# A change to a kernel

A Trainium2 kernel in Tile. Each change is traced through the code before it is run; then its result is given, and at the end why.

## The inputs

From the reference program:

~~~python
D_MODEL = 1024
BATCH = 1
SEQ = 1024
DEPTH = 1
D_MIX = D_MODEL
D_HYENA = D_MIX // 2
D_ATTN = D_MIX - D_HYENA
HEAD_DIM = 64
N_Q_HEADS = D_ATTN // HEAD_DIM
N_KV_HEADS = N_Q_HEADS // 4
GQA_GROUP = N_Q_HEADS // N_KV_HEADS
WINDOW = 128
BLOCK = 128
ROPE_THETA = 10000.0
HYENA_ORDER = 2
SHORT_CONV = 3
FILTER_EMB = 33
FILTER_HIDDEN = 64
N_DIRS = 2
DECAY_TARGET = 1e-2
FAST_DECAY_PCT = 0.3
SLOW_DECAY_PCT = 1.5
EPS = 1e-6
N_HY_PROJ = (HYENA_ORDER + 1) * D_HYENA
D_KV = N_KV_HEADS * HEAD_DIM
D_IN = N_HY_PROJ + D_HYENA + D_ATTN + 2 * D_KV + D_ATTN
kernel_name = "hymba_hyena_swa_hybrid_encoder"
F32 = jnp.float32
_drawn_inputs = setup_inputs
def setup_inputs(seed: int = 0) -> dict:
    key = jax.random.key(seed)
    ks = jax.random.split(key, 24)
    nrm = lambda k, shape, s: jax.random.normal(k, shape, F32) * s
    return {
        'x': nrm(ks[0], (BATCH, SEQ, D_MODEL), 1.0),
        'norm_g': 1.0 + nrm(ks[1], (DEPTH, D_MODEL), 0.02),
        'w_in': nrm(ks[2], (DEPTH, D_MODEL, D_IN), D_MODEL ** -0.5),
        'conv_w': nrm(ks[3], (DEPTH, SHORT_CONV, N_HY_PROJ), SHORT_CONV ** -0.5),
        'conv_b': nrm(ks[4], (DEPTH, N_HY_PROJ), 0.01),
        'filt_w1': nrm(ks[5], (DEPTH, FILTER_EMB, FILTER_HIDDEN), FILTER_EMB ** -0.5),
        'filt_b1': nrm(ks[6], (DEPTH, FILTER_HIDDEN), 0.1),
        'filt_w2': nrm(ks[7], (DEPTH, FILTER_HIDDEN, FILTER_HIDDEN), FILTER_HIDDEN ** -0.5),
        'filt_b2': nrm(ks[8], (DEPTH, FILTER_HIDDEN), 0.1),
        'filt_w3': nrm(ks[9], (DEPTH, FILTER_HIDDEN, FILTER_HIDDEN), FILTER_HIDDEN ** -0.5),
        'filt_b3': nrm(ks[10], (DEPTH, FILTER_HIDDEN), 0.1),
        'filt_w4': nrm(ks[11], (DEPTH, FILTER_HIDDEN, HYENA_ORDER * N_DIRS * D_HYENA), FILTER_HIDDEN ** -0.5),
        'filt_sin_freq': 1.0 + nrm(ks[12], (DEPTH, FILTER_HIDDEN), 0.02),
        'hyena_bias': nrm(ks[13], (DEPTH, HYENA_ORDER, D_HYENA), 1.0),
        'q_norm_g': 1.0 + nrm(ks[14], (DEPTH, HEAD_DIM), 0.02),
        'k_norm_g': 1.0 + nrm(ks[15], (DEPTH, HEAD_DIM), 0.02),
        'attn_sink': nrm(ks[16], (DEPTH, N_Q_HEADS), 0.5),
        'hy_out_norm_g': 1.0 + nrm(ks[17], (DEPTH, D_HYENA), 0.02),
        'attn_out_norm_g': 1.0 + nrm(ks[18], (DEPTH, D_ATTN), 0.02),
        'w_out': nrm(ks[19], (DEPTH, D_MIX, D_MODEL), D_MIX ** -0.5),
    }
def setup_inputs(seed=0):
    import zlib
    import numpy as np
    out = dict(_drawn_inputs(seed))
    spreads = {}
    factors = {'filt_sin_freq': 4.912,
     'q_norm_g': 8.0,
     'k_norm_g': 8.0,
     'attn_sink': 8.0,
     'hy_out_norm_g': 35.867,
     'attn_out_norm_g': 34.316,
     'conv_b': 4.243}
    for name, (base, spread) in spreads.items():
        noise = np.random.default_rng([zlib.crc32(name.encode()), seed]).standard_normal(out[name].shape)
        drawn = base * np.exp(spread * noise) if base else spread * noise
        out[name] = __import__('jax').numpy.asarray(drawn.astype(out[name].dtype))
    for name, factor in factors.items():
        out[name] = (out[name] * factor).astype(out[name].dtype)
    return out
~~~

## The kernel

This version passes the check below.

~~~python
import math
from contextlib import ExitStack
import numpy as np
import concourse.bass as bass
import concourse.tile as tile
from concourse import mybir
F32 = mybir.dt.float32
F32R = mybir.dt.float32r
BF16 = mybir.dt.bfloat16
I32 = mybir.dt.int32
AF = mybir.ActivationFunctionType
ALU = mybir.AluOpType
AX = mybir.AxisListType
PSUM = bass.MemoryType.PSUM
DRAM = bass.MemoryType.DRAM
P = 128
S = 1024
DM = 1024
R8 = 8
CH = 128
NEG = -1.0e30
EPS = 1e-6
NG, NF, NM, NT = 3, 3, 2, 1
PREP, LAG = 1, 10
XL, WR, SHARE0 = 2, 2, 6
SHARE = (1.1, 1.1, 1.1, 1.1)
RT = math.sqrt(0.5)
TWO_PI_A = 6.28125
TWO_PI_B = 2.0 * math.pi - 6.28125
MAGIC = 12582912.0
def view(ap, off, dims):
    return bass.AP(
        tensor=ap.tensor, offset=ap.offset + off, ap=[list(ap.ap[0])] + [list(d) for d in dims]
    )
class Kernel:
    def __init__(self, tc, a, out, dbg=None):
        self.tc, self.nc, self.a, self.out = tc, tc.nc, a, out
        self.dbg = dbg or {}
        self.n = 0
    def dump(self, name, ap):
        if name in self.dbg:
            self.nc.sync.dma_start(self.dbg[name], ap)
    def nm(self, s):
        self.n += 1
        return f"{s}_{self.n}"
    def rsqrt(self, pool, ssq, n, inv_n, steps=None):
        nc = self.nc
        v = pool.tile([P, n], F32, tag=f"rsv{n}", name=self.nm("rsv"))
        vh = pool.tile([P, n], F32, tag=f"rsh{n}", name=self.nm("rsh"))
        t = pool.tile([P, n], F32, tag=f"rst{n}", name=self.nm("rst"))
        y = pool.tile([P, n], F32, tag=f"rsy{n}", name=self.nm("rsy"))
        V = nc.vector
        ops = [
            lambda: V.tensor_scalar(out=v, in0=ssq, scalar1=inv_n, scalar2=EPS, op0=ALU.mult, op1=ALU.add),
            lambda: V.tensor_scalar(
                out=vh, in0=ssq, scalar1=-0.5 * inv_n, scalar2=-0.5 * EPS, op0=ALU.mult, op1=ALU.add
            ),
            lambda: V.tensor_scalar(
                out=y.bitcast(I32), in0=v.bitcast(I32), scalar1=-0.5, scalar2=float(0x5F3759DF),
                op0=ALU.mult, op1=ALU.add,
            ),
        ]
        if n == 1:
            newton = [lambda: V.tensor_scalar(out=t, in0=y, scalar1=y, scalar2=vh, op0=ALU.mult, op1=ALU.mult)]
        else:
            newton = [
                lambda: V.tensor_tensor(out=t, in0=y, in1=y, op=ALU.mult),
                lambda: V.tensor_tensor(out=t, in0=t, in1=vh, op=ALU.mult),
            ]
        newton.append(lambda: V.scalar_tensor_tensor(out=y, in0=t, scalar=1.5, in1=y, op0=ALU.add, op1=ALU.mult))
        ops += 3 * newton
        if steps is None:
            for f in ops:
                f()
        else:
            steps += ops
        return y
    def constants(self, cp):
        nc, a = self.nc, self.a
        self.ident = cp.tile([P, P], F32, name="ident")
        nc.sync.dma_start(self.ident, a["ident"])
        self.identr = cp.tile([P, P], F32R, name="identr")
        nc.scalar.copy(self.identr, self.ident)
        self.identb = cp.tile([P, P], BF16, name="identb")
        nc.scalar.copy(self.identb, self.ident)
        self.conv_w = cp.tile([P, 12, 3], F32, name="conv_w")
        nc.sync.dma_start(self.conv_w, a["conv_w"])
        self.conv_b = cp.tile([P, 12], F32, name="conv_b")
        nc.sync.dma_start(self.conv_b, a["conv_b"])
        self.gn = cp.tile([P, 8], F32, name="gn")
        nc.sync.dma_start(self.gn, a["out_g"])
        self.gx = cp.tile([P, 8], F32, name="gx")
        nc.scalar.dma_start(self.gx, a["norm_g"])
        self.ones = cp.tile([P, P], F32, name="ones")
        nc.vector.memset(self.ones, 1.0)
        self.zssq = cp.tile([P, 4, 8], F32, name="zssq")
    def load_x(self, xp):
        self.xt = []
        for h in range(2):
            xt = xp.tile([P, 8, 512], F32, tag="x", name=self.nm("x"), bufs=2)
            for k in range(0, 8, 2):
                self.nc.sync.dma_start(xt[:, k : k + 2], self.a["x_t"][h][:, k : k + 2])
            self.xt.append(xt)
    def prepare_x(self, h, xp, ps):
        nc = self.nc
        V = nc.vector
        xt = self.xt[h]
        acc = xp.tile([P, 512], F32, tag="xa", name=self.nm("xa"))
        for k in range(8):
            sq = xp.tile([P, 512], F32, tag="xsq", name=self.nm("xsq"), bufs=3)
            if k == 0:
                nc.scalar.activation(acc, xt[:, k], AF.Square)
            else:
                nc.scalar.activation(sq, xt[:, k], AF.Square)
                V.tensor_tensor(out=acc, in0=acc, in1=sq, op=ALU.add)
        pt = ps.tile([P, 4, 2], F32, tag="g", name=self.nm("xss"))
        for t in range(4):
            nc.tensor.matmul(
                pt[:, t, 0:1], acc[:, t * P : (t + 1) * P], self.ones[:, 0:1], start=True, stop=True
            )
        rstd = self.rsqrt(xp, pt[:, :, 0:1].rearrange("p a b -> p (a b)"), 4, 1.0 / DM)
        row = ps.tile([P, 512], F32, tag="g", name=self.nm("xr"))
        for t in range(4):
            dg = xp.tile([P, P], F32, tag="dg", name=self.nm("dg"), bufs=2)
            V.tensor_scalar(out=dg, in0=self.ident, scalar1=rstd[:, t : t + 1], scalar2=None, op0=ALU.mult)
            nc.tensor.matmul(row[:, t * P : (t + 1) * P], self.ones, dg, start=True, stop=True)
        sl = slice(512 * h, 512 * h + 512)
        for k in range(8):
            V.scalar_tensor_tensor(
                out=xt[:, k], in0=xt[:, k], scalar=self.gx[:, k : k + 1], in1=row, op0=ALU.mult, op1=ALU.mult
            )
            hi = self.h_hi[:, k, sl]
            nc.scalar.copy(hi, xt[:, k])
            e = nc.gpsimd if k % XL == XL - 1 else V
            e.tensor_tensor(out=self.h_lo[:, k, sl], in0=xt[:, k], in1=hi.bitcast(F32), op=ALU.subtract)
    def project(self, ct, evac):
        nc = self.nc
        raw = self.wp.tile([P, 8, P], F32, tag="wraw", name=self.nm("wraw"))
        nc.sync.dma_start(raw, self.a["w_in"][ct])
        hi = self.wp.tile([P, 8, P], F32R, tag="whi", name=self.nm("whi"))
        lo = self.wp.tile([P, 8, P], F32R, tag="wlo", name=self.nm("wlo"))
        nc.scalar.copy(hi, raw)
        self.wlo_engine.tensor_tensor(out=lo, in0=raw, in1=hi.bitcast(F32), op=ALU.subtract)
        for h in range(2):
            pt = self.pj.tile([P, 512], F32, tag="proj", name=self.nm("proj"))
            sl = slice(512 * h, 512 * h + 512)
            for k in range(8):
                nc.tensor.matmul(pt, hi[:, k], self.h_hi[:, k, sl], start=k == 0, stop=False)
                nc.tensor.matmul(pt, hi[:, k], self.h_lo[:, k, sl], start=False, stop=False)
                nc.tensor.matmul(pt, lo[:, k], self.h_hi[:, k, sl], start=False, stop=k == 7)
            evac(h, pt)
            yield 5.2
    def hyena_tile(self, n, s, sp, ps):
        nc = self.nc
        ct = 4 * n + s
        raw = sp.tile([P, S], F32, tag="raw", name=self.nm("hraw"))
        sc = sp.tile([P, S], F32, tag="sc", name=self.nm("hsc"))
        def evac(h, pt):
            nc.scalar.copy(raw[:, 512 * h : 512 * h + 512], pt)
        yield from self.project(ct, evac)
        w = self.conv_w
        nc.gpsimd.tensor_scalar(
            out=sc, in0=raw, scalar1=w[:, ct, 1:2], scalar2=self.conv_b[:, ct : ct + 1],
            op0=ALU.mult, op1=ALU.add,
        )
        for o, i, j in ((slice(1, S), slice(0, S - 1), 0), (slice(0, S - 1), slice(1, S), 2)):
            nc.vector.scalar_tensor_tensor(
                out=sc[:, o], in0=raw[:, i], scalar=w[:, ct, j : j + 1], in1=sc[:, o],
                op0=ALU.mult, op1=ALU.add,
            )
        taps = sc.rearrange("p (b a) -> p a b", a=8)
        u = raw.rearrange("p (a c) -> p a c", a=8)
        for h in range(2):
            pt = ps.tile([P, 4, P], F32, tag="g", name=self.nm("uT"))
            for k in range(4):
                t = 4 * h + k
                nc.tensor.transpose(pt[:, k, :], taps[:, t], self.ident)
            nc.scalar.copy(u[:, 4 * h : 4 * h + 4, :], pt)
        nc.sync.dma_start(self.hy[n, s], u)
    def gate_tile(self, c, sp):
        nc = self.nc
        raw = sp.tile([P, S], F32, tag="raw", name=self.nm("graw"))
        def evac(h, pt):
            nc.scalar.activation(raw[:, 512 * h : 512 * h + 512], pt, AF.Silu)
        yield from self.project((12 if c < 4 else 18) + c, evac)
        nc.scalar.mul(raw, raw, self.gn[:, c : c + 1])
        nc.sync.dma_start(self.gt[:, c], raw)
    def rope_table(self, qk, ap):
        nc, a = self.nc, self.a
        gq = ap.tile([P, 2, 64], F32, tag="gq", name=self.nm("gq"), bufs=2)
        nc.scalar.dma_start(gq, a["qk_g"][qk].partition_broadcast(P))
        tab = ap.tile([P, 2, 8, 64], F32, tag="tab", name=self.nm("tab"), bufs=2)
        nc.scalar.dma_start(tab, a["rope"])
        for cs in range(2):
            nc.vector.tensor_tensor(
                out=tab[:, cs], in0=tab[:, cs], in1=view(gq[:, cs], 0, [[0, 8], [1, 64]]), op=ALU.mult
            )
        return tab
    def pair_weights(self, p, ap):
        nc = self.nc
        hi = ap.tile([P, 2, 8, P], F32R, tag="phi", name=self.nm("phi"))
        lo = ap.tile([P, 2, 8, P], F32R, tag="plo", name=self.nm("plo"))
        for c in range(2):
            raw = self.wp.tile([P, 8, P], F32, tag="wraw", name=self.nm("praw"))
            nc.sync.dma_start(raw, self.a["w_in"][16 + 2 * p + c])
            nc.scalar.copy(hi[:, c], raw)
            self.wlo_engine.tensor_tensor(out=lo[:, c], in0=raw, in1=hi[:, c].bitcast(F32), op=ALU.subtract)
        return hi, lo
    def qkv_half(self, p, w, tab, half, sp, ap):
        nc = self.nc
        V = nc.vector
        hi, lo = w
        raw = sp.tile([P, S], F32, tag="raw", name=self.nm("qraw"))
        for n in range(2):
            pt = self.pj.tile([P, 2, 2, P], F32, tag="proj", name=self.nm("qkv"))
            for b in range(2):
                j = 4 * half + 2 * n + b
                tok = slice(j * P, (j + 1) * P)
                for k in range(8):
                    hh, hl = self.h_hi[:, k, tok], self.h_lo[:, k, tok]
                    nc.tensor.matmul(pt[:, b], hh, hi[:, :, k], start=k == 0, stop=False)
                    nc.tensor.matmul(pt[:, b], hh, lo[:, :, k], start=False, stop=False)
                    nc.tensor.matmul(pt[:, b], hl, hi[:, :, k], start=False, stop=k == 7)
            nc.scalar.copy(raw[:, 512 * n : 512 * n + 512], pt.rearrange("p a b c -> p (a b c)"))
            yield 5.2
        nh = 4 if p < 2 else 2
        x = raw.rearrange("p (j h d) -> p j h d", j=4, h=4)[:, :, 0:nh]
        m = sp.tile([P, S], F32, tag="sc", name=self.nm("qm"))
        m = view(m, 0, [[nh * 64, 4], [64, nh], [1, 64]])
        nc.scalar.activation(m, x, AF.Square)
        ssq = ap.tile([P, 4 * nh], F32, tag=f"qssq{nh}", name=self.nm("qssq"))
        V.tensor_reduce(out=ssq, in_=view(m, 0, [[64, 4 * nh], [1, 64]]), axis=AX.X, op=ALU.add)
        r = self.rsqrt(ap, ssq, 4 * nh, 1.0 / 64)
        if p < 2:
            V.tensor_scalar(out=r, in0=r, scalar1=0.125, scalar2=None, op0=ALU.mult)
        V.tensor_tensor(out=x, in0=x, in1=view(r[:], 0, [[nh, 4], [1, nh], [0, 64]]), op=ALU.mult)
        tab = tab[:, :, 4 * half : 4 * half + 4]
        for d in range(2):
            V.tensor_tensor(
                out=m[:, :, :, 32 * d : 32 * d + 32], in0=x[:, :, :, 32 - 32 * d : 64 - 32 * d],
                in1=view(tab[:, 1], 32 * d, [[64, 4], [0, nh], [1, 32]]), op=ALU.mult,
            )
        V.tensor_tensor(out=x, in0=x, in1=view(tab[:, 0], 0, [[64, 4], [0, nh], [1, 64]]), op=ALU.mult)
        V.tensor_tensor(out=x, in0=x, in1=m, op=ALU.add)
        dst = self.qd[4 * half : 4 * half + 4, :, 256 * p : 256 * p + 256].rearrange("j r c -> r j c")
        nc.sync.dma_start(dst, raw.rearrange("p (j c) -> p j c", j=4))
        yield 0.0
    def filter_mlp(self, mp, keep, ps):
        nc, a = self.nc, self.a
        zT = mp.tile([66, 512], F32, name="zT")
        nc.scalar.dma_start(zT, a["zT"])
        w1 = mp.tile([66, P], F32, name="w1")
        w23 = mp.tile([P, 2, P], F32, name="w23")
        nc.vector.memset(w1, 0.0)
        nc.vector.memset(w23, 0.0)
        fb = mp.tile([P, 4], F32, name="fb")
        for h in range(2):
            r = slice(64 * h, 64 * h + 64)
            nc.scalar.dma_start(w1[33 * h : 33 * h + 33, r], a["filt_w1"])
            nc.scalar.dma_start(w23[r, 0, r], a["filt_w2"])
            nc.scalar.dma_start(w23[r, 1, r], a["filt_w3"])
            nc.scalar.dma_start(fb[r, :], a["filt_b"])
        V = nc.vector
        h = None
        for l in range(3):
            pt = ps.tile([P, 512], F32, tag="g", name=self.nm("mlp"))
            if l == 0:
                nc.tensor.matmul(pt, w1, zT, start=True, stop=True)
            else:
                nc.tensor.matmul(pt, w23[:, l - 1, :], h, start=True, stop=True)
            y = mp.tile([P, 512], F32, tag="my", name=self.nm("my"))
            k = mp.tile([P, 512], F32, tag="mk", name=self.nm("mk"))
            V.tensor_scalar(
                out=y, in0=pt, scalar1=fb[:, l : l + 1], scalar2=fb[:, 3:4], op0=ALU.add, op1=ALU.mult
            )
            V.tensor_scalar(
                out=k, in0=y, scalar1=1.0 / (2.0 * math.pi), scalar2=MAGIC, op0=ALU.mult, op1=ALU.add
            )
            V.tensor_scalar(out=k, in0=k, scalar1=-MAGIC, scalar2=None, op0=ALU.add)
            V.scalar_tensor_tensor(out=y, in0=k, scalar=-TWO_PI_A, in1=y, op0=ALU.mult, op1=ALU.add)
            V.scalar_tensor_tensor(out=y, in0=k, scalar=-TWO_PI_B, in1=y, op0=ALU.mult, op1=ALU.add)
            V.tensor_scalar(
                out=y, in0=y, scalar1=3.1415925, scalar2=-3.1415925, op0=ALU.min, op1=ALU.max
            )
            h = mp.tile([P, 512], F32, tag="mh", name=self.nm("mh"), bufs=2)
            nc.scalar.activation(h, y, AF.Sin)
        hh = keep.tile([P, S], F32R, name="hh")
        hl = keep.tile([64, S], F32R, name="hl")
        self.hh, self.hl = hh, hl
        for n in range(2):
            cols, src = slice(512 * n, 512 * n + 512), h[64 * n : 64 * n + 64]
            for k in range(2):
                nc.scalar.copy(hh[64 * k : 64 * k + 64, cols], src)
            own = hh[64 * n : 64 * n + 64, cols]
            V.tensor_tensor(out=hl[:, cols], in0=src, in1=own.bitcast(F32), op=ALU.subtract)
        self.h3 = h
    def filter_weights(self, mp, keep, ps):
        nc, a = self.nc, self.a
        V = nc.vector
        h = self.h3
        w4 = mp.tile([64, 2, 2, 4, CH], F32, name="w4")
        nc.scalar.dma_start(w4, a["filt_w4"].rearrange("h (o d s c) -> h o d s c", o=2, d=2, s=4))
        wd = mp.tile([64, 2, 4, 2, CH], F32, name="wd")
        for o in range(2):
            for d, op in ((0, ALU.add), (1, ALU.subtract)):
                V.tensor_tensor(out=wd[:, o, :, d, :], in0=w4[:, o, 0], in1=w4[:, o, 1], op=op)
        self.wf = keep.tile([P, 2, 4, 2, CH], F32R, name="wf")
        nc.scalar.copy(self.wf[0:64], wd)
        V.tensor_tensor(out=self.wf[64:128], in0=wd, in1=self.wf[0:64].bitcast(F32), op=ALU.subtract)
        self.e0 = keep.tile([33, 512], F32, name="e0")
        hb = mp.tile([1, 2, 512], F32, name="hb")
        nc.scalar.dma_start(hb, a["hyena_bias"])
        for o in range(2):
            pt = ps.tile([1, 512], F32, tag="g", name=self.nm("e0p"))
            nc.tensor.matmul(pt, h[0:64, 0:1], w4[0:64, o, 0].rearrange("p s c -> p (s c)"), start=True, stop=True)
            V.tensor_tensor(out=self.e0[32 * o : 32 * o + 1], in0=pt, in1=hb[:, o], op=ALU.add)
    def filter_spectrum(self, o, s, fp, ps):
        nc = self.nc
        V = nc.vector
        ADD, SUB = ALU.add, ALU.subtract
        dec = fp.tile([P, 8, CH], F32, tag="dec", name=self.nm("dec"), bufs=1)
        nc.sync.dma_start(dec, self.a["decay"][s])
        eo = fp.tile([P, 8, 2, CH], F32, tag="eo", name=self.nm("eo"), bufs=1)
        wf = self.wf[:, o, s].rearrange("p e c -> p (e c)")
        for t in range(0, 8, 2):
            pt = ps.tile([P, 2, 2, CH], F32, tag="f", name=self.nm("gen"))
            for k in range(2):
                pf = pt[:, k].rearrange("p e c -> p (e c)")
                cols = slice((t + k) * P, (t + k + 1) * P)
                nc.tensor.matmul(pf, self.hh[:, cols], wf, start=True, stop=False)
                nc.tensor.matmul(pf, self.hl[:, cols], wf[0:64], start=False, stop=True)
            V.tensor_tensor(
                out=eo[:, t : t + 2], in0=pt, in1=view(dec[:, t], 0, [[CH, 2], [0, 2], [1, CH]]), op=ALU.mult
            )
            yield 1.1
        V.tensor_copy(eo[0:1, 0, 0, :], self.e0[32 * o : 32 * o + 1, s * CH : (s + 1) * CH])
        pos, neg = self.d, self.dn
        def dft(out, terms):
            for n, (m, t, e) in enumerate(terms):
                nc.tensor.matmul(out, m, eo[:, t, e], start=n == 0, stop=n == len(terms) - 1)
        def x_part(out, t):
            if t in (0, 4):
                dft(out[:, 0], [(pos[:, t, 0], t, 0)])
                dft(out[:, 1], [(pos[:, t, 1], t, 1)])
            else:
                dft(out[:, 0], [(pos[:, t, 0], t, 0), (pos[:, 8 - t, 0], 8 - t, 0)])
                dft(out[:, 1], [(pos[:, t, 1], t, 1), (pos[:, 8 - t, 1], 8 - t, 1)])
        def y_part(out, t):
            dft(out[:, 0], [(pos[:, t, 1], t, 0), (neg[:, 2 + t, :], 8 - t, 0)])
            dft(out[:, 1], [(neg[:, t - 1, :], t, 1), (pos[:, 8 - t, 0], 8 - t, 1)])
        def bank(a, b):
            pt = ps.tile([P, 2, 2, CH], F32, tag="f", name=self.nm("dft"))
            for k, (f, t) in enumerate((a, b)):
                f(pt[:, k], t)
            return pt
        def tmp(tag, n=2):
            return fp.tile([P, n, 2, CH], F32, tag=tag, name=self.nm(tag), bufs=1)
        def copied(pt):
            t = fp.tile([P, 2, 2, CH], F32, tag="c0", name=self.nm("fc"), bufs=2)
            nc.scalar.copy(t, pt)
            return t
        def tt(out, x, y, op):
            V.tensor_tensor(out=out, in0=x, in1=y, op=op)
        kt = fp.tile([P, 8, 2, CH], F32, tag="kt", name=self.nm("kt"), bufs=1)
        def two(q, r):
            return view(kt[:], q * 2 * CH, [[(r - q) * 2 * CH, 2], [1, 2 * CH]])
        flat = [[1, 2 * CH]]
        tq = tmp("t")
        x04 = copied(bank((x_part, 0), (x_part, 4)))
        tt(tq[:, 0], x04[:, 0], x04[:, 1], ADD)
        tt(tq[:, 1], x04[:, 0], x04[:, 1], SUB)
        xy2 = bank((x_part, 2), (y_part, 2))
        gh = fp.tile([P, 2, 2, 2, CH], F32, tag="b4", name=self.nm("gh"))
        tt(gh[:, 0], tq, xy2, ADD)
        tt(gh[:, 1], tq, xy2, SUB)
        yield 2.4
        xy1 = copied(bank((x_part, 1), (y_part, 1)))
        xy3 = bank((x_part, 3), (y_part, 3))
        uv = fp.tile([P, 2, 2, 2, CH], F32, tag="b4", name=self.nm("uv"))
        tt(uv[:, 0], xy1, xy3, ADD)
        tt(uv[:, 1], xy1, xy3, SUB)
        yield 1.4
        W = 2 * CH
        g01 = view(gh[:], 0, [[2 * W, 2]] + flat)
        h01 = view(gh[:], W, [[2 * W, 2]] + flat)
        uv0 = view(uv[:], 0, [[3 * W, 2]] + flat)
        tt(two(0, 2), g01, uv0, ADD)
        tt(two(4, 6), g01, uv0, SUB)
        uw = tmp("t")
        tt(uw[:, 0], uv[:, 1, 0], uv[:, 0, 1], ADD)
        tt(uw[:, 1], uv[:, 1, 0], uv[:, 0, 1], SUB)
        uwf = view(uw[:], 0, [[W, 2]] + flat)
        for q, r, c in ((1, 7, RT), (5, 3, -RT)):
            V.scalar_tensor_tensor(out=two(q, r), in0=uwf, scalar=c, in1=h01, op0=ALU.mult, op1=ADD)
        yield 3.2
        return kt
    def butterfly(self, s, d, out, inverse, bp):
        V = self.nc.vector
        ADD, SUB = ALU.add, ALU.subtract
        ef = bp.tile([P, 2, 2, 2, CH], F32, tag="b4", name=self.nm("ef"))
        ml = bp.tile([P, 2, 2, 2, CH], F32, tag="b4", name=self.nm("ml"))
        V.tensor_tensor(out=ef[:, 0], in0=s[:, 0:2], in1=s[:, 2:4], op=ADD)
        V.tensor_tensor(out=ef[:, 1], in0=s[:, 0:2], in1=s[:, 2:4], op=SUB)
        V.tensor_tensor(out=ml[:, 0], in0=d[:, 0:2], in1=d[:, 2:4, ::-1], op=ADD)
        V.tensor_tensor(out=ml[:, 1], in0=d[:, 0:2], in1=d[:, 2:4, ::-1], op=SUB)
        def dst(q0, c0, q1, c1):
            if inverse:
                q0, q1 = (8 - q0) % 8, (8 - q1) % 8
            o0, o1 = (2 * q0 + c0) * CH, (2 * q1 + c1) * CH
            return view(out[:], o0, [[o1 - o0, 2], [1, CH]])
        e0, f0, e1, f1 = ef[:, 0, 0], ef[:, 0, 1], ef[:, 1, 0], ef[:, 1, 1]
        ap_, mp_, am, mm = ml[:, 0, 0], ml[:, 0, 1], ml[:, 1, 0], ml[:, 1, 1]
        V.tensor_tensor(out=dst(0, 0, 0, 1), in0=e0, in1=f0, op=ADD)
        V.tensor_tensor(out=dst(4, 0, 4, 1), in0=e0, in1=f0, op=SUB)
        V.tensor_tensor(out=dst(2, 0, 6, 1), in0=e1, in1=f1[:, ::-1], op=ADD)
        V.tensor_tensor(out=dst(6, 0, 2, 1), in0=e1, in1=f1[:, ::-1], op=SUB)
        gp = bp.tile([P, 2, CH], F32, tag="gp", name=self.nm("gp"), bufs=1)
        gm = bp.tile([P, 2, CH], F32, tag="gm", name=self.nm("gm"), bufs=1)
        V.tensor_tensor(out=gp, in0=mp_, in1=mm[:, ::-1], op=ADD)
        V.tensor_tensor(out=gm, in0=mm, in1=mp_[:, ::-1], op=SUB)
        for o, c, x, y in (
            (dst(1, 0, 7, 1), RT, gp, ap_),
            (dst(5, 0, 3, 1), -RT, gp, ap_),
            (dst(7, 0, 1, 1), RT, gm, am),
            (dst(3, 0, 5, 1), -RT, gm, am),
        ):
            V.scalar_tensor_tensor(out=o, in0=x, scalar=c, in1=y, op0=ALU.mult, op1=ADD)
    def long_conv(self, kt, u, gate, out, bp, ps):
        nc = self.nc
        V = nc.vector
        ADD, SUB, MUL = ALU.add, ALU.subtract, ALU.mult
        def dft(t):
            pt = ps.tile([P, 2, 2, CH], F32, tag="f", name=self.nm("fw"))
            for k in range(2):
                for c in range(2):
                    nc.tensor.matmul(pt[:, k, c], self.d[:, t + k, c], u[:, t + k], start=True, stop=True)
            return pt
        sm = bp.tile([P, 4, 2, CH], F32, tag="b4", name=self.nm("sm"))
        df = bp.tile([P, 4, 2, CH], F32, tag="b4", name=self.nm("df"))
        for t in (0, 2):
            p0 = dft(t)
            c0 = bp.tile([P, 2, 2, CH], F32, tag="c0", name=self.nm("c0"), bufs=2)
            nc.scalar.copy(c0, p0)
            p4 = dft(t + 4)
            V.tensor_tensor(out=sm[:, t : t + 2], in0=c0, in1=p4, op=ADD)
            V.tensor_tensor(out=df[:, t : t + 2], in0=c0, in1=p4, op=SUB)
            yield 1.3
        x = bp.tile([P, 8, 2, CH], F32, tag="x", name=self.nm("X"))
        self.butterfly(sm, df, x, False, bp)
        yield 5.5
        y = bp.tile([P, 8, 2, CH], F32, tag="eo", name=self.nm("Y"), bufs=1)
        def spread(c):
            return view(kt[:], c * CH, [[2 * CH, 8], [0, 2], [1, CH]])
        V.tensor_tensor(out=y, in0=x, in1=spread(1), op=MUL)
        V.tensor_tensor(out=x, in0=x, in1=spread(0), op=MUL)
        yield 4.4
        V.tensor_tensor(out=x[:, :, 0], in0=x[:, :, 0], in1=y[:, :, 1], op=SUB)
        V.tensor_tensor(out=x[:, :, 1], in0=x[:, :, 1], in1=y[:, :, 0], op=ADD)
        sm = bp.tile([P, 4, 2, CH], F32, tag="b4", name=self.nm("ism"))
        df = bp.tile([P, 4, 2, CH], F32, tag="b4", name=self.nm("idf"))
        V.tensor_tensor(out=sm, in0=x[:, 0:4], in1=x[:, 4:8], op=ADD)
        V.tensor_tensor(out=df, in0=x[:, 0:4], in1=x[:, 4:8], op=SUB)
        yield 4.4
        v = bp.tile([P, 8, 2, CH], F32, tag="x", name=self.nm("V"))
        self.butterfly(sm, df, v, True, bp)
        yield 5.5
        for t in (0, 4):
            pt = ps.tile([P, 4, CH], F32, tag="f", name=self.nm("inv"))
            for k in range(4):
                for c in range(2):
                    nc.tensor.matmul(pt[:, k], self.di[:, t + k, c], v[:, t + k, c], start=c == 0, stop=c == 1)
            V.tensor_tensor(out=out[:, t : t + 4], in0=pt, in1=gate[:, t : t + 4], op=MUL)
            yield 0.6
    def hyena_quarter(self, s, bp, ps):
        nc = self.nc
        kt = self.kt
        def rows(tag, bufs):
            return bp.tile([P, 8, CH], F32, tag=tag, name=self.nm(tag), bufs=bufs)
        u, g1, g2 = rows("u", 2), rows("g", 2), rows("g", 2)
        for n, t in enumerate((u, g1, g2)):
            nc.sync.dma_start(t, self.hy[n, s])
        z = rows("u", 2)
        yield from self.long_conv(kt, u, g1, z, bp, ps)
        kt = yield from self.filter_spectrum(1, s, bp, ps)
        z2 = rows("u", 2)
        yield from self.long_conv(kt, z, g2, z2, bp, ps)
        for t in range(8):
            sq = bp.tile([P, 2, CH], F32, tag="gp", name=self.nm("zsq"), bufs=1)[:, 0]
            nc.scalar.activation(sq, z2[:, t], AF.Square, accum_out=self.zssq[:, s, t : t + 1])
        nc.sync.dma_start(self.zd[s], z2)
        if s < 3:
            self.kt = yield from self.filter_spectrum(0, s + 1, bp, ps)
    def attention_setup(self, ap):
        nc, a = self.nc, self.a
        V = nc.vector
        self.mask3 = ap.tile([P, 3, P], F32, name="mask3", bufs=1)
        nc.scalar.dma_start(self.mask3, a["mask_max"])
        mt = ap.tile([P, 3, P], F32, tag="mj", name="mt", bufs=1)
        nc.scalar.dma_start(mt[:, 0:2], a["mask_t"])
        self.mtb = ap.tile([P, 2, P], BF16, name="mtb", bufs=1)
        nc.scalar.copy(self.mtb, mt[:, 0:2])
        self.sink = ap.tile([P, 8], F32, name="sink", bufs=1)
        nc.scalar.dma_start(self.sink, a["attn_sink"].partition_broadcast(P))
        one = ap.tile([P, 2], F32, name="one", bufs=1)
        V.memset(one[:, 0:1], 1.0)
        V.memset(one[:, 1:2], 0.0)
        self.one = one
        self.kt1 = ap.tile([P, 2, S], F32R, name="kt1", bufs=1)
        self.kt2 = ap.tile([66, 2, S], F32R, name="kt2", bufs=1)
        self.vv = ap.tile([P, 8, 2, 66], F32, name="vv", bufs=1)
        nc.scalar.copy(self.vv[:, :, :, 64:66], view(one[:], 0, [[0, 16], [1, 2]]).rearrange("p (a b) c -> p a b c", a=8))
    def block_operands(self, j, ap, ps):
        nc = self.nc
        V = nc.vector
        raw = ap.tile([P, 12, 64], F32, tag="qkv", name=self.nm("qkv"))
        nc.sync.dma_start(raw.rearrange("p h d -> p (h d)"), self.qd[j])
        qq = ap.tile([P, 8, 130], F32R, tag="qq", name=self.nm("qq"), bufs=2)
        nc.scalar.copy(qq[:, :, 64:128], raw[:, 0:8])
        V.tensor_tensor(out=qq[:, :, 0:64], in0=raw[:, 0:8], in1=qq[:, :, 64:128].bitcast(F32), op=ALU.subtract)
        nc.scalar.copy(qq[:, :, 129:130], self.mask3[:, 1, 0:8].rearrange("p (a b) -> p a b", b=1))
        kk = ap.tile([P, 2, 194], F32R, tag="kk", name=self.nm("kk"), bufs=1)
        nc.scalar.copy(
            view(kk[:], 0, [[194, 2], [64, 2], [1, 64]]), view(raw[:, 8:10], 0, [[64, 2], [0, 2], [1, 64]])
        )
        V.tensor_tensor(out=kk[:, :, 128:192], in0=raw[:, 8:10], in1=kk[:, :, 0:64].bitcast(F32), op=ALU.subtract)
        nc.scalar.copy(kk[:, :, 192:194], view(self.one[:], 0, [[0, 2], [1, 2]]))
        nc.scalar.copy(self.vv[:, j, :, 0:64], raw[:, 10:12])
        for lo, n_, dst in ((0, P, self.kt1), (P, 66, self.kt2)):
            pt = ps.tile([P, 2, P], F32R, tag="m", name=self.nm("kT"))
            for g in range(2):
                nc.tensor.transpose(pt[0:n_, g], kk[:, g, lo : lo + n_], self.identr)
            nc.scalar.copy(dst[0:n_, :, j * P : (j + 1) * P], pt[0:n_].bitcast(F32))
        return qq
    def attention_max(self, j, qq, ap, ps):
        nc = self.nc
        V = nc.vector
        k0, k1 = max(j - 1, 0), min(j + 1, 7)
        nk = k1 - k0 + 1
        mask = self.mask3[:, 1 - (j - k0) : 1 - (j - k0) + nk]
        mx = ap.tile([P, 8], F32, tag="mx", name=self.nm("mx"))
        qa, qb = [], []
        for g in range(2):
            pt = ps.tile([P, 4, P], F32R, tag="m", name=self.nm("aT"))
            for h in range(4):
                nc.tensor.transpose(pt[:, h], qq[:, 4 * g + h, 0:128], self.identr)
            at = ap.tile([P, 4, P], F32R, tag="qa", name=self.nm("qa"), bufs=4)
            nc.scalar.copy(at, pt.bitcast(F32))
            qa.append(at)
        for g in range(2):
            for h in range(4):
                pm = ps.tile([P, 3, P], F32, tag="m", name=self.nm("smax"))
                nc.tensor.matmul(
                    pm[:, 0:nk].rearrange("p a b -> p (a b)"), qa[g][:, h],
                    self.kt1[:, g, k0 * P : (k1 + 1) * P], start=True, stop=True,
                )
                junk = ap.tile([P, 3, P], F32, tag="mj", name=self.nm("mj"), bufs=1)
                V.tensor_tensor_reduce(
                    out=junk[:, 0:nk], in0=pm[:, 0:nk], in1=mask, op0=ALU.add, op1=ALU.max,
                    scale=1.0, scalar=NEG, accum_out=mx[:, 4 * g + h : 4 * g + h + 1],
                )
        V.tensor_tensor(out=mx, in0=mx, in1=self.sink, op=ALU.max)
        negm = qq[:, :, 128:129].rearrange("p a b -> p (a b)")
        V.tensor_scalar(out=negm, in0=mx, scalar1=-1.0, scalar2=None, op0=ALU.mult)
        es = ap.tile([P, 8], F32, tag="es", name=self.nm("es"))
        V.tensor_tensor(out=es, in0=self.sink, in1=negm.bitcast(F32), op=ALU.add)
        nc.scalar.activation(es, es, AF.Exp)
        for g in range(2):
            pt = ps.tile([P, 4, P], F32R, tag="m", name=self.nm("bT"))
            for h in range(4):
                nc.tensor.transpose(pt[0:66, h], qq[:, 4 * g + h, 64:130], self.identr)
            bt = ap.tile([66, 4, P], F32R, tag="qb", name=self.nm("qb"), bufs=4)
            nc.scalar.copy(bt, pt[0:66].bitcast(F32))
            qb.append(bt)
        o = ap.tile([P, 8, 64], F32, tag="ao", name=self.nm("ao"), bufs=3)
        return j, k0, nk, qa, qb, es, o
    def attention_scores(self, blk, g, hp, ap, ps):
        nc = self.nc
        j, k0, nk, qa, qb, es, o = blk
        st = ps.tile([P, 4, 2 * P], F32, tag="st", name=self.nm("st"))
        av = qa[g][:, 2 * hp : 2 * hp + 2].rearrange("p a b -> p (a b)")
        bv = qb[g][:, 2 * hp : 2 * hp + 2].rearrange("p a b -> p (a b)")
        for n in range(nk):
            kb = k0 + n
            edge = 0 if kb < j else (1 if kb > j else None)
            keys = slice(kb * P, (kb + 1) * P)
            nc.tensor.matmul(st[:, n], self.kt1[:, g, keys], av, start=True, stop=False)
            nc.tensor.matmul(st[:, n], self.kt2[:, g, keys], bv, start=False, stop=edge is None)
            if edge is not None:
                nc.tensor.matmul(
                    st[:, n].rearrange("p (a b) -> p a b", a=2), self.identb,
                    view(self.mtb[:, edge], 0, [[0, 2], [1, P]]), start=False, stop=True,
                )
        pf = ap.tile([P, 3, 2 * P], F32, tag="pf", name=self.nm("pf"), bufs=3)
        nc.scalar.activation(pf[:, 0:nk], st[:, 0:nk], AF.Exp)
        return pf
    def attention_values(self, blk, g, hp, probs, ap, ps):
        nc = self.nc
        V = nc.vector
        j, k0, nk, qa, qb, es, o = blk
        pv = ps.tile([P, 2, 66], F32, tag="pv", name=self.nm("pv"))
        for h in range(2):
            for n in range(nk):
                cols = slice(h * P, (h + 1) * P)
                nc.tensor.matmul(pv[:, h], probs[:, n, cols], self.vv[:, k0 + n, g], start=n == 0, stop=n == nk - 1)
        h0 = 4 * g + 2 * hp
        den = ap.tile([P, 2], F32, tag="den", name=self.nm("den"))
        V.tensor_tensor(out=den, in0=pv[:, :, 64:65].rearrange("p a b -> p (a b)"), in1=es[:, h0 : h0 + 2], op=ALU.add)
        V.reciprocal(den, den)
        V.tensor_tensor(
            out=o[:, h0 : h0 + 2], in0=pv[:, :, 0:64], in1=view(den[:], 0, [[1, 2], [0, 64]]), op=ALU.mult
        )
    def attention_norm(self, blk, ap):
        nc = self.nc
        of = blk[-1].rearrange("p h d -> p (h d)")
        sq = ap.tile([P, 512], F32, tag="mj", name=self.nm("osq"), bufs=1)
        ssq = ap.tile([P, 1], F32, tag="ossq", name=self.nm("ossq"))
        nc.scalar.activation(sq, of, AF.Square, accum_out=ssq)
        rstd = self.rsqrt(ap, ssq, 1, 1.0 / 512)
        nc.scalar.mul(of, of, rstd[:, 0:1])
        nc.sync.dma_start(self.od[blk[0]], of)
    def output_weights(self, c, op, sp):
        nc = self.nc
        raw = sp.tile([P, DM], F32, tag="wraw", name=self.nm("woraw"))
        nc.sync.dma_start(raw, self.a["w_out"][c * P : (c + 1) * P])
        nc.scalar.copy(self.woh[:, c], raw)
        nc.gpsimd.tensor_tensor(out=self.wol[:, c], in0=raw, in1=self.woh[:, c].bitcast(F32), op=ALU.subtract)
    def hyena_output(self, c, rstd, sp, ps):
        nc = self.nc
        V = nc.vector
        g = sp.tile([P, S], F32, tag="gate", name=self.nm("gate"))
        nc.sync.dma_start(g, self.gt[:, c])
        y = sp.tile([P, 8, P], F32, tag="y", name=self.nm("y"))
        nc.sync.dma_start(y, self.zd[c])
        for t in range(8):
            nc.scalar.mul(y[:, t], y[:, t], rstd[:, t : t + 1])
        for h in range(2):
            pt = ps.tile([P, 4, P], F32, tag="t", name=self.nm("yT"))
            for k in range(4):
                nc.tensor.transpose(pt[:, k], y[:, 4 * h + k], self.ident)
            gv = g.rearrange("p (b a) -> p a b", a=8)[:, 4 * h : 4 * h + 4]
            V.tensor_tensor(out=gv, in0=pt, in1=gv, op=ALU.mult)
        nc.scalar.copy(self.yh[:, c], g)
        V.tensor_tensor(out=self.yl[:, c], in0=g, in1=self.yh[:, c].bitcast(F32), op=ALU.subtract)
    def output_operands(self, j, op, ps):
        nc, a = self.nc, self.a
        V = nc.vector
        rows = slice(j * P, (j + 1) * P)
        xt = op.tile([P, DM], F32, tag="xr", name=self.nm("xr"))
        nc.sync.dma_start(xt, a["x"][rows])
        g = op.tile([P, 4, P], F32, tag="ga", name=self.nm("ga"))
        nc.sync.dma_start(g, self.gt[:, 4:8, rows])
        of = op.tile([P, 512], F32, tag="of", name=self.nm("of"))
        nc.sync.dma_start(of, self.od[j])
        pt = ps.tile([P, 4, P], F32, tag="t", name=self.nm("oT"))
        for c in range(4):
            nc.tensor.transpose(pt[:, c], of[:, c * P : (c + 1) * P], self.ident)
        V.tensor_tensor(out=g, in0=pt, in1=g, op=ALU.mult)
        ah = op.tile([P, 4, P], F32R, tag="ah", name=self.nm("ah"))
        al = op.tile([P, 4, P], F32R, tag="al", name=self.nm("al"))
        nc.scalar.copy(ah, g)
        V.tensor_tensor(out=al, in0=g, in1=ah.bitcast(F32), op=ALU.subtract)
        return j, xt, ah, al
    def output_part(self, blk, n, c0, po):
        nc = self.nc
        j, xt, ah, al = blk
        rows = slice(j * P, (j + 1) * P)
        cols = slice(512 * n, 512 * n + 512)
        for c in range(c0, c0 + 4):
            yh, yl = (self.yh[:, c, rows], self.yl[:, c, rows]) if c < 4 else (ah[:, c - 4], al[:, c - 4])
            nc.tensor.matmul(po, yh, self.woh[:, c, cols], start=c == 0, stop=False)
            nc.tensor.matmul(po, yh, self.wol[:, c, cols], start=False, stop=False)
            nc.tensor.matmul(po, yl, self.woh[:, c, cols], start=False, stop=c == 7)
        if c0 == 4:
            nc.vector.tensor_tensor(out=xt[:, cols], in0=po, in1=xt[:, cols], op=ALU.add)
            nc.sync.dma_start(self.out[rows, cols], xt[:, cols])
    def run(self):
        tc, nc, a = self.tc, self.nc, self.a
        with ExitStack() as top:
            def pool(stack, name, bufs, **kw):
                return stack.enter_context(tc.tile_pool(name=name, bufs=bufs, reuse_waits="tile", **kw))
            def banks(stack, name, side="left", **tags):
                p = tc.tile_pool(name=name, bufs=1, space=PSUM, reuse_waits="tile", side=side)
                return Banks(stack.enter_context(p), tags)
            dp = top.enter_context(tc.tile_pool(name="scratch", bufs=1, space=DRAM))
            self.gt = dp.tile([P, 8, S], F32, name="gt")
            self.qd = dp.tile([8, P, 768], F32, name="qd")
            self.zd = [dp.tile([P, 8, CH], F32, name=f"zd{s}") for s in range(4)]
            self.hy = {
                (n, s): dp.tile([P, 8, CH], F32, name=f"hy{n}{s}") for n in range(3) for s in range(4)
            }
            self.od = [dp.tile([P, 512], F32, name=f"od{j}") for j in range(8)]
            cp = pool(top, "const", 1)
            self.constants(cp)
            left, right, psum = ExitStack(), ExitStack(), ExitStack()
            hp = pool(left, "hT", 1)
            self.h_hi = hp.tile([P, 8, S], F32R, name="h_hi")
            self.h_lo = hp.tile([P, 8, S], F32R, name="h_lo")
            sp = Defaults(pool(left, "stage", 1), raw=2, sc=1)
            self.wp = Defaults(pool(left, "w", 2), whi=2, wlo=2, wraw=WR)
            self.wlo_engine = nc.gpsimd
            self.pj = pool(psum, "pj", 2, space=PSUM)
            psr = ExitStack()
            pg = banks(psum, "psG", g=NG)
            pf = banks(psr, "psF", side="right", f=NF)
            ps = Both(pg, pf)
            keep = pool(right, "mlpk", 1, side="right")
            qs = ExitStack()
            qp = pool(qs, "qkv", 1)
            def run_all(*gens):
                for g in gens:
                    for _ in g:
                        pass
            def chain(*gens):
                for g in gens:
                    yield from g
            def weave(a, b, share, whole=True):
                ta = tb = 0.0
                while a is not None or b is not None:
                    if a is None and not whole:
                        return
                    if b is None or (a is not None and ta * share <= tb):
                        try:
                            ta += next(a)
                        except StopIteration:
                            a = None
                    else:
                        try:
                            tb += next(b)
                        except StopIteration:
                            b = None
            H = [[self.hyena_tile(n, s, sp, ps) for n in range(3)] for s in range(4)]
            G = [self.gate_tile(c, sp) for c in range(8)]
            with ExitStack() as px:
                mp = pool(px, "mlp", 1, side="right")
                with ExitStack() as py:
                    xp = pool(py, "x", 1, side="right")
                    self.load_x(xp)
                    self.prepare_x(0, xp, ps)
                    w = self.pair_weights(2, qp)
                    tab_k = self.rope_table(1, qp)
                    self.prepare_x(1, xp, ps)
                    self.filter_mlp(mp, keep, ps)
                self.filter_weights(pool(px, "w4", 1, side="right"), keep, ps)
            tab_q = self.rope_table(0, qp)
            dpool = pool(right, "dft", 1, side="right")
            self.d = dpool.tile([P, 8, 2, P], F32, name="d")
            self.dn = dpool.tile([P, 6, P], F32, name="dn")
            self.di = dpool.tile([P, 8, 2, P], F32, name="di")
            nc.scalar.dma_start(self.d, a["dft"])
            nc.scalar.dma_start(self.dn, a["dft_neg"])
            nc.scalar.dma_start(self.di, a["dft_inv"])
            cpool = Defaults(pool(right, "spectrum", 1, side="right"), b4=4)
            def first():
                yield from chain(*(self.qkv_half(2, w, tab_k, h, sp, qp) for h in range(2)))
                yield from H[0][0]
                for p in range(2):
                    v = self.pair_weights(p, qp)
                    yield from chain(*(self.qkv_half(p, v, tab_q, h, sp, qp) for h in range(2)))
                    yield from H[0][1 + p]
            def spectrum():
                self.kt = yield from self.filter_spectrum(0, 0, cpool, ps)
            weave(spectrum(), first(), SHARE0)
            qs.close()
            bp = Split(cpool, Defaults(pool(right, "conv", 1, side="right"), x=1), ("x", "u", "g", "gp", "gm"))
            fill = [H[1] + G[0:3], H[2] + G[3:6], H[3] + G[6:8]]
            for s in range(3):
                weave(self.hyena_quarter(s, bp, ps), chain(*fill[s]), SHARE[s])
            left.close()
            psum.close()
            ap = pool(top, "attn", 2)
            pa = banks(top, "psA", st=1, m=NM, pv=1)
            def attention():
                self.attention_setup(ap)
                qq = {j: self.block_operands(j, ap, pa) for j in range(2)}
                yield 1.0
                blk = {0: self.attention_max(0, qq.pop(0), ap, pa)}
                yield 1.0
                units = [(j, g, hp) for j in range(8) for g in range(2) for hp in range(2)]
                probs = {0: self.attention_scores(blk[0], 0, 0, ap, pa)}
                for n, (j, g, hp) in enumerate(units):
                    k = n % 4
                    if k == 0 and j < 6:
                        qq[j + 2] = self.block_operands(j + 2, ap, pa)
                    if n + 1 < len(units):
                        nj, ng, nhp = units[n + 1]
                        probs[n + 1] = self.attention_scores(blk[nj], ng, nhp, ap, pa)
                    if k == 1 and j < 7:
                        blk[j + 1] = self.attention_max(j + 1, qq.pop(j + 1), ap, pa)
                    self.attention_values(blk[j], g, hp, probs.pop(n), ap, pa)
                    if k == 1 and j > 0:
                        self.attention_norm(blk.pop(j - 1), ap)
                    yield 3.0
                self.attention_norm(blk.pop(7), ap)
                yield 0.0
            att = attention()
            weave(self.hyena_quarter(3, bp, ps), att, SHARE[3], whole=False)
            right.close()
            psr.close()
            ps = banks(top, "psB", side="right", o=2, t=NT)
            op = pool(top, "out", 1, side="right")
            self.woh = op.tile([P, 8, DM], F32R, name="woh")
            self.wol = op.tile([P, 8, DM], F32R, name="wol")
            self.yh = op.tile([P, 4, S], F32R, name="yh")
            self.yl = op.tile([P, 4, S], F32R, name="yl")
            bp = pool(top, "blockO", 2, side="right")
            xp = pool(top, "hy_out", 1, side="right")
            def preparation():
                ztot = xp.tile([P, 8], F32, name="ztot")
                nc.vector.tensor_reduce(
                    out=ztot, in_=self.zssq.rearrange("p s t -> p t s"), axis=AX.X, op=ALU.add
                )
                rstd = self.rsqrt(xp, ztot, 8, 1.0 / 512)
                for c in range(8):
                    self.output_weights(c, op, xp)
                    if c < 4:
                        self.hyena_output(c, rstd, xp, ps)
                    yield
            def output_block(j):
                ready = self.output_operands(j, bp, ps)
                yield
                po = [ps.tile([P, 512], F32, tag="o", name=self.nm("po")) for _ in range(2)]
                for k in range(4):
                    self.output_part(ready, k % 2, 4 * (k // 2), po[k % 2])
                    yield
            def outputs():
                nxt = output_block(0)
                next(nxt)
                for j in range(8):
                    cur = nxt
                    for k in range(4):
                        if k == 3 and j < 7:
                            nxt = output_block(j + 1)
                            next(nxt)
                        next(cur)
                        yield
            prep, outs = preparation(), outputs()
            n = 0
            for _ in att:
                for _ in range(PREP):
                    next(prep, None)
                if n >= LAG:
                    next(outs)
                n += 1
            for _ in outs:
                pass
class Defaults:
    def __init__(self, pool, **tags):
        self.pool, self.tags = pool, tags
    def tile(self, shape, dtype, tag, name, bufs=None):
        return self.pool.tile(shape, dtype, tag=tag, name=name, bufs=self.tags.get(tag, bufs or 1))
class Split:
    def __init__(self, first, second, tags):
        self.pools, self.tags = (first, second), tags
    def tile(self, shape, dtype, tag, name, bufs=None):
        return self.pools[tag in self.tags].tile(shape, dtype, tag=tag, name=name, bufs=bufs)
class Both:
    def __init__(self, *pools):
        self.of = {t: p for p in pools for t in p.tags}
    def tile(self, shape, dtype, tag, name):
        return self.of[tag].tile(shape, dtype, tag, name)
class Banks:
    def __init__(self, pool, tags):
        self.pool, self.tags = pool, tags
    def tile(self, shape, dtype, tag, name, bufs=None):
        return self.pool.tile(shape, dtype, tag=tag, name=name, bufs=self.tags[tag])
def shape_constants():
    f32 = np.float32
    i = np.arange(P)
    c = {"ident": np.eye(P, dtype=f32)}
    ang = 2.0 * np.pi * np.outer(8 * i[:, None] + np.arange(8), i + 0.5).reshape(P, 8, P) / 2048.0
    d = np.stack([np.cos(ang), -np.sin(ang)], axis=2)
    c["dft"] = d.astype(f32)
    c["dft_neg"] = np.concatenate([-d[:, 1:4, 0], -d[:, 5:8, 1][:, ::-1]], axis=1).astype(f32)
    c["dft_inv"] = (d / 1024.0).transpose(3, 1, 2, 0).astype(f32)
    tok = (8 * i[None, :] + np.arange(8)[:, None]).reshape(-1)
    t = np.linspace(0.0, 1.0, S, dtype=f32)
    f = np.linspace(1e-4, 15, 16, dtype=f32)
    w = (2.0 * math.pi * np.arange(S, dtype=f32) / S).astype(f32)
    fw = (f[None, :] * w[:, None]).astype(f32)
    z = np.concatenate([t[:, None], np.cos(fw), -np.sin(fw)], axis=1).astype(f32)[tok]
    c["zT"] = np.concatenate([z[:512].T, z[512:].T], axis=0)
    deltas = np.linspace(math.log(1e-2) / 1.5, math.log(1e-2) / 0.3, 512, dtype=f32)
    decay = np.exp(-t[:, None] * np.abs(deltas)[None, :]).astype(f32)
    c["decay"] = decay.reshape(P, 8, 4, CH).transpose(2, 0, 1, 3)
    pos = (128 * np.arange(8)[None, :] + i[:, None]).astype(f32)
    inv = (10000.0 ** (-np.arange(32, dtype=f32) / 32)).astype(f32)
    an = (pos[:, :, None] * inv).astype(f32)
    co, si = np.cos(an), np.sin(an)
    c["rope"] = np.stack([np.concatenate([co, co], -1), np.concatenate([-si, si], -1)], axis=1).astype(f32)
    left = np.where(i[:, None] <= i[None, :], 0.0, NEG).astype(f32)
    right = np.where(i[None, :] <= i[:, None], 0.0, NEG).astype(f32)
    c["mask_max"] = np.stack([left, np.zeros_like(left), right], axis=1)
    c["mask_t"] = np.stack([left.T, right.T], axis=1)
    return c
def laid_out(x):
    f = {}
    f["x"] = x["x"][0]
    f["x_t"] = x["x"][0].reshape(2, 512, 8, P).transpose(0, 3, 2, 1)
    f["norm_g"] = x["norm_g"][0].reshape(8, P).T
    f["w_in"] = x["w_in"][0].reshape(8, P, 26, P).transpose(2, 1, 0, 3)
    f["conv_w"] = x["conv_w"][0].reshape(3, 12, P).transpose(2, 1, 0)
    f["conv_b"] = x["conv_b"][0].reshape(12, P).T
    f["out_g"] = np.concatenate([x["hy_out_norm_g"][0], x["attn_out_norm_g"][0]]).reshape(8, P).T
    f["filt_w1"] = x["filt_w1"][0]
    f["filt_w2"] = x["filt_w2"][0]
    f["filt_w3"] = x["filt_w3"][0]
    f["filt_w4"] = x["filt_w4"][0]
    f["filt_b"] = np.stack([x["filt_b1"][0], x["filt_b2"][0], x["filt_b3"][0], x["filt_sin_freq"][0]], axis=1)
    f["hyena_bias"] = x["hyena_bias"]
    q, k = x["q_norm_g"][0], x["k_norm_g"][0]
    f["qk_g"] = np.stack([np.stack([g, np.concatenate([g[32:], g[:32]])]) for g in (q, k)])
    f["attn_sink"] = x["attn_sink"][0]
    f["w_out"] = x["w_out"][0]
    f.update(shape_constants())
    return {n: np.ascontiguousarray(v) for n, v in f.items()}
def kernel(**inputs):
    import concourse.bacc as bacc
    from concourse.bass_utils import run_bass_kernel_spmd
    arrays = laid_out({n: np.asarray(v) for n, v in inputs.items()})
    nc = bacc.Bacc("TRN2", target_bir_lowering=False, num_devices=1)
    aps, given = {}, {}
    for n, v in arrays.items():
        aps[n] = nc.dram_tensor(f"in_{n}", v.shape, mybir.dt.from_np(v.dtype), kind="ExternalInput").ap()
        given[f"in_{n}"] = v
    out = nc.dram_tensor("out_x", (S, DM), F32, kind="ExternalOutput").ap()
    with tile.TileContext(nc) as tc:
        Kernel(tc, aps, out).run()
    r = run_bass_kernel_spmd(nc, [given], core_ids=[0])
    return r.results[0]["out_x"].reshape(1, S, DM)
~~~

## The check

Each version is built for the chip and then run in the instruction-level simulator with its race detector on. The run must end, and the outputs must be finite and agree with the reference within bounds. A version can fail by a data race, a semaphore race, a deadlock, NaN or inf, wrong values, a read of memory that it has not written, or a refusal by the build. The simulator fills memory that was never written with NaN and refuses most reads of bytes that still belong to an earlier tile. Tile gives a tile its slot at its first write; tiles of one tag take their slots in the order in which the code first writes them, while other ready work may be reordered; a deadlock over slots is found when the kernel is built.

## Change 1, to the kernel above

~~~diff
--- before.py
+++ after.py
@@ -21,9 +21,10 @@
 NEG = -1.0e30
 EPS = 1e-6
 NG, NF, NM, NT = 3, 3, 2, 1
-PREP, LAG = 1, 10
+LAG = 6
 XL, WR, SHARE0 = 2, 2, 6
-SHARE = (1.1, 1.1, 1.1, 1.1)
+LEAD = 15
+SHARE = (1.1, 1.1, 1.1, 0.15)
 RT = math.sqrt(0.5)
 TWO_PI_A = 6.28125
 TWO_PI_B = 2.0 * math.pi - 6.28125
@@ -718,7 +719,7 @@
                 while a is not None or b is not None:
                     if a is None and not whole:
                         return
-                    if b is None or (a is not None and ta * share <= tb):
+                    if b is None or (a is not None and ta * share <= tb + LEAD):
                         try:
                             ta += next(a)
                         except StopIteration:
@@ -836,13 +837,11 @@
             prep, outs = preparation(), outputs()
             n = 0
             for _ in att:
-                for _ in range(PREP):
-                    next(prep, None)
-                if n >= LAG:
+                next(prep, None)
+                if n >= LAG and next(prep, 1) == 1:
                     next(outs)
                 n += 1
-            for _ in outs:
-                pass
+            run_all(prep, outs)
 class Defaults:
     def __init__(self, pool, **tags):
         self.pool, self.tags = pool, tags
~~~

### Trace

1. The diff, in order.
 - Constants: `PREP` goes, `LAG` 10 becomes 6, `LEAD = 15` is new, and `SHARE[3]` goes from 1.1 to 0.15.
 - `weave`: the test that picks generator `a` becomes `ta * share <= tb + LEAD`. All five calls are affected, so the trace order of tags `f`, `g`, `proj`, the stage tags and the attention tags moves.
 - Final loop: one unconditional `next(prep, None)` per step. From `n >= LAG` a second prep step is taken, and `outs` advances only when prep is exhausted. Touched are `woh`, `wol`, `yh`, `yl`, the psB tags `o` and `t`, and the DRAM tiles `od`, `gt`, `zd`.
 - Tail: `run_all(prep, outs)` replaces the drain of `outs`.

2. Names. `PREP` was read only in the removed line `for _ in range(PREP)`, so nothing is left dangling. `run_all` is a local function of `run`, defined before this point. `LEAD` is a module global. All resolve.

3. First weave: `weave(spectrum(), first(), SHARE0)` with share 6. Trip 1: 0 <= 15, so the spectrum goes. Its yields 1.1, 1.1 give ta = 2.2 and 13.2 <= 15, so a third step is taken; at ta = 3.3, 19.8 > 15 and `first()` goes. Does anything in either depend on the other's trace position? The spectrum reads `hh`, `hl`, `wf`, `e0`, `d` and `dn`, all written or issued before the call. It writes `cpool` tags and bank tag `f`. `first()` uses `raw`, `sc`, `w*`, `qp` tags and banks `proj` and `g`. The tags are disjoint, and `whole` is True, so both finish before `qs.close()`. Nothing is read early here.

4. Weaves for s = 0, 1, 2 at 1.1. The quarter starts with about 13 units of lead. It reads `self.hy[n, s]`, while the fill writes `H[s + 1]`, i.e. `hy[n, s+1]`. `H[0]` was completed by `first()`, and each later `H[s]` by the preceding whole weave. `self.kt` for s+1 is set inside quarter s itself. The tags are `f` and conv tags against `raw`, `sc`, `w*`, `g`, `proj`. The order of first writes inside each tag is unchanged, since each tag belongs to one side. No new slot cycle arises.

5. Weave for s = 3: `weave(self.hyena_quarter(3, bp, ps), att, SHARE[3], whole=False)`. How many steps does `att` get? Yields of one `long_conv`: 2 x 1.3 + 5.5 + 4.4 + 4.4 + 5.5 + 2 x 0.6 = 23.6. `filter_spectrum(1, 3)`: 4 x 1.1 + 2.4 + 1.4 + 3.2 = 11.4. `if s < 3` is false. The total is 2 x 23.6 + 11.4 = 58.6. The largest left side is 58.6 x 0.15 = 8.79, never above 0 + 15. So `a` is chosen on every trip, tb stays 0, and after StopIteration `if a is None and not whole: return` leaves. `att` has run zero steps. Before the change, at share 1.1, `att` collected about 64 units at 3.0 per unit, roughly 22 steps, before this return.

6. Does an unstarted `att` break storage? `ap` and `pa` were opened before the weave. Banks: `st` is 4 x 256 x 4 = 4096 B, two banks; `m` 2; `pv` 1; that makes 5. psB adds `o` 2 and `t` 1, giving 8 after `psr.close()`. `ap` stays open to the end, and the set of pools open together is unchanged. `attention_setup` now runs after `right.close()`, but reads nothing from `right`. The storage holds.

7. Numbering of `att` yields as loop index n. n = 0: setup plus operands 0 and 1. n = 1: `attention_max(0)`. Unit u = 4j + k then yields at n = u + 2, so 2 to 33. The last `yield 0.0` is n = 34. There are 35 trips.

8. `prep` has 8 yields, of value None. n = 0..5 take c = 0..5. n = 6: the first `next` takes c = 6; the second, `next(prep, 1)`, takes c = 7 and returns None, and `None == 1` is false. n = 7: `next(prep, None)` ends the generator, `next(prep, 1)` returns 1, and `next(outs)` runs for the first time. So `yh`, `yl`, `woh` and `wol` are all traced before any `output_part`. Calls of `outs` run from n = 7 to 34, 28 of the 32 available, so no StopIteration escapes; the last 4 come from `run_all`.

9. Is `od[j]` written before `output_operands(j)` reads it? The writer is `nc.sync.dma_start(self.od[blk[0]], of)` in `attention_norm`, called by `if k == 1 and j > 0: self.attention_norm(blk.pop(j - 1), ap)`. For block 0 this is unit (1, 1), u = 5, n = 7, and it runs before that trip's body. The reader is `nc.sync.dma_start(of, self.od[j])`. Call 0 of `outs`, at n = 7, runs `output_block(0)`. Write, then read: block 0 closes, with no step to spare.

10. Block 1. `outs` makes the next block at `k == 3`, so `output_operands(1)` is in call 3, at n = 7 + 3 = 10. `attention_norm` for block 1 is in unit (2, 1), u = 9, n = 11. The read of `od[1]` is traced one trip before its only write. Could an earlier write exist? `od` is `dp.tile([P, 512], ...)` per j, and only `attention_norm` writes it. None does.

11. Middle and last blocks. The operands of block j are at call 4j - 1, n = 4j + 6, and the write is at n = 4j + 7 for j up to 6. Block 4: read at 22, write at 23. Blocks 1 to 6 are all early by one trip. Block 7: read at n = 34, and `self.attention_norm(blk.pop(7), ap)` runs before that yield, so it is in order.

12. Can dependency tracking repair this? Dependencies come from accesses already traced. At n = 10 `od[1]` has no writer, so the load can get no read-after-write edge; the later store could only be ordered after the load. The load therefore takes bytes of a DRAM scratch tile that were never written, and if let through NaN would travel through `of`, the transpose, `g`, `ah` and `po` into the output. The other reads in that function, `a["x"]` and `self.gt[:, 4:8, rows]`, were written by the inputs and the gate tiles in fill 1 and fill 2.

13. Weighing. The weave changes, the storage and the prep order hold. The fault is a trace-order fault fixed by arithmetic, present on every schedule: `od[1]` is read before it exists. It is met first as a read of unwritten memory, ahead of NaN in an output. A builder refusal of a tile with no writer is a lesser possibility, and the printed lines do not decide it. The forecast is failure by an unwritten read.

Verdict before the run: it reads memory that it has not written, or goes out of bounds (chance of passing: 4 in 100).

### Result

The version produced NaN or inf.

~~~text
NonfiniteError: od1_76 has 65536 nan elements, 100%
~~~

## Trying a fix

Step 10 found it: `od1_76` is the DRAM tile `od[1]`, and its 128 x 512 = 65536 elements are 100% NaN because its load precedes its only store. `LAG = 6` sets this off. The first `next(outs)` must come one trip later, at n = 8.

~~~diff
--- before.py
+++ after.py
@@ -22,5 +22,5 @@
 EPS = 1e-6
 NG, NF, NM, NT = 3, 3, 2, 1
-LAG = 6
+LAG = 8
 XL, WR, SHARE0 = 2, 2, 6
 LEAD = 15
~~~

Prep takes c = 0..7 at n = 0..7, so `outs` starts at n = 8. `output_operands(j)` for j = 1 to 6 falls at n = 4j + 7, after `attention_norm` of the same trip; blocks 0 and 7 are also ordered. LAG 7 would still start at n = 7. The 27 calls leave five for `run_all`. Pools and tile counts stay as they were. The remaining risk is a race from the new weave, hidden until now, but the tags on its two sides are separate. Chance of passing: 93 in 100.

The patched version passed the check.

The run confirms that `LAG = 8` cures the order; it was not run on a chip. From block 1 to block 6 the store and the load share a trip, store first, so no trip is spare. It gives up one trip of early `outs` and the doubled prep step: prep is exhausted at n = 8, before the second `next` can yield. No other printed place needs mending.

## Why change 1 failed

The rule comes from the code: `self.od[j]` must be stored by `attention_norm` before `output_operands(j)` loads it, in trace order. Before the change, the last `weave` advanced `att` by 23 steps before the final loop, and `LAG` 10 held `outs` back ten trips more. The change leaves `att` unstarted there, and the doubled prep step with `LAG = 6` lets `outs` start at n = 7. The fix text's "`LAG = 6` sets this off" is therefore incomplete: with the 23 steps kept, a `LAG` of 6 would not put these loads before their stores. A chip would be harmed too (not run): the load takes old DRAM bytes, and no printed line orders it after the store.

The trace in hindsight. Step 10 decided the case, and recounting confirms 58.6, 8.79, 35 trips and 28 calls of `outs`. Step 5 is one short in "roughly 22 steps", and its first two steps are not "3.0 per unit": at share 1.1, `att` must reach 64.46, which takes two steps of 1.0 and 21 of 3.0, so 23. Step 13 is false in "met first as a read of unwritten memory, ahead of NaN in an output": the check reported the NaN contents of `od1_76`, so the kind of failure in the verdict is wrong too, though the load of unwritten bytes is the cause. The result settles step 13's doubt about a build refusal: the build accepted a tile read before its writer. The bank sum in step 6 is not contradicted, and the patched version, with the same pools, passed.

To carry over. When a change alters how far one generator runs before a loop that pairs it with a consumer, count the trip of each store and each load of every DRAM scratch tile, middle blocks included, since the first and last blocks here were in order.
